# A change to a kernel

A Trainium2 kernel in raw Bass. Each change is traced through the code before it is run; then its result is given, and at the end why.

## The inputs

From the reference program:

~~~python
D_MODEL = 1024
BATCH = 1
SEQ = 256
DEPTH = 2
DEC_BATCH = 1
DEC_SEQ = 1024
PAST_LEN = 256
GRID_W = 64
N_HEADS = 16
HEAD_DIM = D_MODEL // N_HEADS
WIN_H = 8
WIN_W = 16
Q_BW = WIN_W
KEY_BW = 2 * WIN_W
CTX_QBLOCK = 128
D_FF = ((8 * D_MODEL // 3 + 255) // 256) * 256
N_BANDS = 16
PE_DIM = 1 + 2 * N_BANDS
FILT_W = 64
MOD_SHIFT = 0.05
DECAY_MIN = math.log(1e2) / 1.5
DECAY_MAX = math.log(1e2) / 0.3
N_HY = (DEPTH + 1) // 2
N_NA = DEPTH // 2
ALPHA = (2 * DEPTH) ** 0.25
BETA = (8 * DEPTH) ** -0.25
LN_EPS = 1e-5
kernel_name = "hyena_natten_deepnorm_dit_step"
_drawn_inputs = setup_inputs
def setup_inputs(seed: int = 0) -> dict:
    key = jax.random.key(seed)
    ks = iter(jax.random.split(key, 40))
    f32 = jnp.float32
    def nrm(shape, scale):
        return jax.random.normal(next(ks), shape, f32) * scale
    D = D_MODEL
    return {
        "x_prompt": nrm((BATCH, SEQ, D), 1.0),
        "x_sample": nrm((DEC_BATCH, DEC_SEQ, D), 1.0),
        "cache_k": nrm((DEC_BATCH, N_NA, N_HEADS, PAST_LEN, HEAD_DIM), 1.0),
        "cache_v": nrm((DEC_BATCH, N_NA, N_HEADS, PAST_LEN, HEAD_DIM), 1.0),
        "c": nrm((DEC_BATCH, D), 1.0),
        "c_ctx": nrm((D,), 1.0),
        "ada_w": nrm((DEPTH, D, 6 * D), 0.5 * D ** -0.5),
        "ada_b": nrm((DEPTH, 6 * D), 0.02),
        "ln1_g": 1.0 + nrm((DEPTH, D), 0.02),
        "ln1_b": nrm((DEPTH, D), 0.02),
        "ln2_g": 1.0 + nrm((DEPTH, D), 0.02),
        "ln2_b": nrm((DEPTH, D), 0.02),
        "ffn_w_in": nrm((DEPTH, D, 2 * D_FF), D ** -0.5),
        "ffn_w_out": nrm((DEPTH, D_FF, D), BETA * D_FF ** -0.5),
        "hy_w_in": nrm((N_HY, D, 3 * D), D ** -0.5),
        "hy_sconv_w": nrm((N_HY, 3, 3 * D), 3 ** -0.5),
        "hy_sconv_b": nrm((N_HY, 3 * D), 0.02),
        "hy_pe_w1": nrm((N_HY, PE_DIM, FILT_W), PE_DIM ** -0.5),
        "hy_pe_b1": nrm((N_HY, FILT_W), 0.02),
        "hy_pe_w2": nrm((N_HY, FILT_W, FILT_W), FILT_W ** -0.5),
        "hy_pe_b2": nrm((N_HY, FILT_W), 0.02),
        "hy_pe_w3": nrm((N_HY, FILT_W, 2 * D), FILT_W ** -0.5),
        "hy_sin_freq": 1.0 + nrm((N_HY, 2, FILT_W), 0.1),
        "hy_decay": jax.random.uniform(next(ks), (N_HY, 2 * D), f32, DECAY_MIN, DECAY_MAX),
        "hy_bias": nrm((N_HY, D), 1.0),
        "hy_w_out": nrm((N_HY, D, D), BETA * D ** -0.5),
        "na_w_qkv": nrm((N_NA, D, 3 * D), D ** -0.5),
        "na_rpb": nrm((N_NA, N_HEADS, 2 * WIN_H - 1, 2 * WIN_W - 1), 0.1),
        "na_w_out": nrm((N_NA, D, D), BETA * D ** -0.5),
    }
def setup_inputs(seed=0):
    import zlib
    import numpy as np
    out = dict(_drawn_inputs(seed))
    spreads = {}
    factors = {'cache_k': 8.0, 'cache_v': 7.547, 'na_rpb': 64.0}
    for name, (base, spread) in spreads.items():
        noise = np.random.default_rng([zlib.crc32(name.encode()), seed]).standard_normal(out[name].shape)
        drawn = base * np.exp(spread * noise) if base else spread * noise
        out[name] = __import__('jax').numpy.asarray(drawn.astype(out[name].dtype))
    for name, factor in factors.items():
        out[name] = (out[name] * factor).astype(out[name].dtype)
    return out
~~~

## The kernel

This version passes the check below. Parts that the changes do not touch are left out, as marked.

~~~python
import concourse.bass as bass
from concourse import mybir
from collections import namedtuple
from contextlib import ExitStack
import math
import numpy as np
F32 = mybir.dt.float32
F32R = mybir.dt.float32r
BF16 = mybir.dt.bfloat16
ALU = mybir.AluOpType
ACT = mybir.ActivationFunctionType
AX = mybir.AxisListType
D = 1024
KT = D // 128
LS, LP = 1024, 256
TOK = LS + LP
# ... lines 17 to 20 left out
NH, HD = 16, 64
# ... lines 22 to 29 left out
RPB_H, RPB_W = 23, 63
# ... lines 31 to 34 left out
E_FILT, E_IN, E_FWD, E_INV, E_OUT, E_FFN, E_QKV = 10, 24, 9, 24, 8, 6 * FC, 24
def hyena_natten_step(nc, t):
    ctx = ExitStack()
    with ctx:
        names = [0]
        def sb(name, shape, dt=F32, where=ctx):
            names[0] += 1
            return where.enter_context(nc.sbuf_tensor(f"{name}_{names[0]}", shape, dt))
        def sem(name, where=ctx):
            names[0] += 1
            if where is ctx:
                return ctx.enter_context(nc.semaphore(f"{name}_{names[0]}"))
            handle = nc.alloc_semaphore(f"{name}_{names[0]}")
            stage_sems.append(handle)
            return handle
# ... lines 50 to 58 left out
        base_w = (nc.sbuf_base + 31) // 32 * 32
# ... lines 60 to 73 left out
        eps = sb("eps", [128, 8])[:, 0:1]
        base_a = (nc.sbuf_base + 31) // 32 * 32
        a_h = sb("a_hi", [128, KT, TOK], F32R)
        a_l = sb("a_lo", [128, KT, TOK], F32R)
        def dram(name, shape):
            return nc.dram_tensor(name, shape, F32).ap()
# ... lines 80 to 83 left out
        q_d = dram("q_d", (2, 8, 128, TOK))
        k_d = dram("k_d", (2, 8, 128, 1536))
        v_d = dram("v_d", (TOK, 8, 2, 128))
        vc_d = dram("vc_d", (8, 128, 2, 2, 128))
# ... lines 88 to 93 stand in the diff
            if c >= 2:
                sp.wait_ge(w_split, at(c - 1, i, n))
            sp.dma_start(raw[:, c % 2, 0:width], src).then_inc(w_loaded[c % 2], 16)
        def split_hi(act, c, i=None, n=0, width=1024, used=None):
# ... lines 98 to 103 left out
            act.activation(wh[:, s, 0:width], raw[:, s, 0:width], ACT.Copy).then_inc(w_hi, 1)
        def split_lo(pool, c, i=None, n=0, width=1024):
            s = c % 2
            pool.wait_ge(w_hi, at(c + 1, i, n))
            pool.tensor_tensor(wl[:, s, 0:width], raw[:, s, 0:width], wh[:, s, 0:width].bitcast(F32),
                               ALU.subtract).then_inc(w_split, 1)
# ... lines 110 to 117 left out
        def wsrc(w):
            return t["w_all"][w, :, :]
# ... lines 120 to 139 left out
        with stage() as st:
            ei = E_FILT
            base = (nc.sbuf_base + 31) // 32 * 32
            sb("arena_f", [128, 25600], F32, st)
            def place(name, at_byte, shape, dt=F32):
                return nc.alloc_sbuf_tensor_at(f"{name}_f", shape, dt, offset=at_byte).ap()
# ... lines 146 to 170 left out
            acc_a = place("ada_acc", REST + 18432, [128, 24, 2])
# ... lines 172 to 174 left out
            pg = [st.enter_context(nc.psum_tensor(f"ps_in{g}", [128, 1536], F32)) for g in range(2)]
            pt = st.enter_context(nc.psum_tensor("ps_tr", [128, 512], F32))
            pa = st.enter_context(nc.psum_tensor("ps_ad", [128, 512], F32))
            m_in, c_in, hdb_ok, mlp_mm, arg_ok, dve_s, hd_ok = [
                sem(n, st) for n in ("m_in", "c_in", "hdb_ok", "mlp_mm", "arg_ok", "dve_s", "hd_ok")]
# ... lines 180 to 192 left out
            TR = ((0, 4, pt), (4, 8, pa), (8, 10, pt))
# ... lines 194 to 213 left out
            def _(sp):
# ... lines 215 to 288 left out
            def _(pool):
# ... lines 290 to 325 left out
            def _(act):
# ... lines 327 to 399 left out
                def high(i, cc, r):
                    b0, b1, src = TR[r]
# ... lines 402 to 407 left out
                for i in range(4):
                    for cc in range(2):
                        for role in range(3):
# ... lines 411 to 416 left out
                            if role == 0:
                                act.wait_ge(tr, 1 + i * 6 + 3 * cc)
                                dst = za
                            elif role == 1:
                                act.wait_ge(x0_out, 1 + i * 32 + 16 * cc)
                                dst = zb
                            else:
                                act.wait_ge(s_out, i * 32 + (16 * cc + 16))
                                act.wait_ge(fold, i * 2 + (cc + 1))
                                dst = zb
# ... lines 427 to 431 left out
            def _(dve):
# ... lines 433 to 505 left out
                def low(i, cc, r):
                    b0, b1, src = TR[r]
# ... lines 508 to 522 left out
                for i in range(4):
                    for cc in range(2):
                        for role in range(3):
# ... lines 526 to 529 left out
                            z, src = (za, zb, zb)[role], pg[j % 2]
# ... lines 531 to 561 left out
            def _(pe):
# ... lines 563 to 581 left out
                def transform(s):
# ... lines 583 to 591 left out
                    ntaps, first = (4, (0, 4)) if j < 8 else (1, (8, 9))
# ... lines 593 to 625 left out
                def transposes(r):
                    b0, b1, dst = TR[r]
# ... lines 628 to 653 left out
        ef0, e0 = e0, e0 + E_FWD
        w0 = e0
        with stage() as st:
            base = (nc.sbuf_base + 31) // 32 * 32
            sb("arena_c", [128, 25600], F32, st)
            def place(name, at_byte, shape, dt=F32):
                return nc.alloc_sbuf_tensor_at(f"{name}_c", shape, dt, offset=base + at_byte).ap()
# ... lines 661 to 673 left out
            b_in, bh_ok, bl_ok, sx_in, an_ok, yp_ok, ya, yb2, g_ok, ah_ok, al_ok = [
                sem(n, st) for n in ("b_in", "bh_ok", "bl_ok", "sx_in", "an_ok", "yp_ok", "ya", "yb", "g_ok", "ah_ok", "al_ok")]
# ... lines 676 to 684 left out
            def _(sp):
                def load_y(n):
                    if n < E_INV:
                        c, w = e0 + n, entry_width(n)
                        if c >= 2:
                            sp.wait_ge(w_split, c - 1)
                        src = y_d[n % 3, 0:w // 128, :, n // 3 * 128:n // 3 * 128 + 128].rearrange("f p n -> p f n")
                        sp.dma_start(raw[:, c % 2, 0:w].rearrange("p (f n) -> p f n", n=128), src).then_inc(w_loaded[c % 2], 16)
                    else:
                        load_entry(sp, e0 + n, wsrc(w0 + n - E_INV))
                def load_inverse(n):
                    if n:
                        sp.wait_ge(bl_ok, n)
# ... lines 698 to 706 stand in the diff
                        load_y(1)
                    for hf in range(2):
                        sp.wait_ge(y_ok, 2 * f + hf + 1)
# ... lines 710 to 715 stand in the diff
                    sp.wait_ge(y_out[hf], 320)
                for c in range(8):
                    if c >= 2:
# ... lines 719 to 724 left out
            def _(pool):
                for f in range(10):
                    if f < 7:
                        split_lo(pool, ef0 + 2 + f)
# ... lines 729 to 731 left out
                    for hf in range(2):
                        pool.wait_ge(pr_ok, 2 * f + hf + 1)
# ... lines 734 to 741 left out
            def _(act):
# ... lines 743 to 770 left out
            def _(dve):
# ... lines 772 to 817 left out
            def _(pe):
                for f in range(9):
# ... lines 820 to 822 left out
                    if f < 8:
                        for pm in range(2):
                            first = 4 * ((pm + f) % 2)
# ... lines 826 to 840 left out
                for c in range(8):
                    out = pi[c % 2]
                    for j in range(3):
                        pe.wait_ge(w_split, e0 + 3 * c + j + 1)
# ... lines 845 to 848 left out
                        if j < 2:
                            use = [2 * f + (f + j) % 2 for f in range(8)]
                            last = products(pe, e0 + 3 * c + j, [
                                (f, ib_h[:, u, :], ib_l[:, u, :], out[:, 512 * j:512 * j + 512])
                                for f, u in enumerate(use)], ((0, 512),))
# ... lines 854 to 858 left out
                        last.then_inc(w_used, 1)
        e0 += E_INV
# ... lines 861 to 878 stand in the diff
                        src = t["cache_kt"][8 * n:8 * n + 8, :, :].rearrange("(a h) d k -> (h d) a k", h=2)
                        dst = zf[:, n, 0:1024].rearrange("p (a k) -> p a k", k=256)
                    else:
                        src = t["cache_v"][4 * n - 8:4 * n - 4, :, :, :].rearrange("a k b d -> k a (b d)")
                        dst = zf[:, n - 2, 0:1024].rearrange("p (a k) -> p a k", k=256)
                    sp.dma_start(dst, src).then_inc(c_in[n % 2], 16)
                def cache_out(n):
                    for hl, x in enumerate((vwh, vwl)):
                        if n < 2:
                            sp.dma_start(k_d[hl, 4 * n:4 * n + 4, :, TOK:1536].rearrange("a p k -> p a k"),
                                         x[:, n, :].bitcast(F32).rearrange("p (a k) -> p a k", k=256)).then_inc(c_out, 16)
                        else:
                            for blk in range(2):
                                sp.dma_start(vc_d[4 * n - 8:4 * n - 4, :, blk, hl, :].rearrange("a k d -> k a d"),
                                             x[:, n, :].bitcast(F32).rearrange("p (a b d) -> p a b d", a=4, b=2)[:, :, blk, :]
                                             ).then_inc(c_out, 16)
# ... lines 895 to 905 left out
                def tile(i, j, kind):
                    n = 8 * kind + j
                    sp.wait_ge(zl_ok, i * 2 + (n + 1))
                    for hl, x in enumerate((zh, zl)):
                        if kind == 0:
                            sp.dma_start(q_d[hl, i * 2 + j, :, :], x[:, j, :].bitcast(F32)).then_inc(z_out[j], 16)
                        else:
                            sp.dma_start(k_d[hl, i * 2 + j, :, 0:TOK], x[:, j, :].bitcast(F32)).then_inc(z_out[j], 16)
                    if kind:
                        sp.dma_start(t["nk"][i * 2 + j, :, :], zf[:, j, LS:TOK]).then_inc(z_out[j], 16)
                with sp.Fori(0, 4) as i:
                    for j in range(2):
                        load_entry(sp, e0 + 3 + j, wsrc(i * 2 + (e0 + 3 + j - wsh)), i, 2)
                        tile(i, j, 0)
                with sp.Fori(0, 3) as i:
                    for j in range(2):
                        load_entry(sp, e0 + 11 + j, wsrc(i * 2 + (e0 + 11 + j - wsh)), i, 2)
                        tile(i, j, 1)
                for c in range(EV + 1, EV + 10):
# ... lines 925 to 940 stand in the diff
                for n in range(4):
                    pool.wait_ge(ch_ok, n + 1)
                    pool.tensor_tensor(vwl[:, n, :], zf[:, n % 2, 0:1024], vwh[:, n, :].bitcast(F32),
# ... lines 944 to 947 left out
                for k in range(KT):
                    pool.wait_ge(w_hi, EV + k + 1)
                    pool.tensor_tensor(vwl[:, k, :], raw[:, (EV + k) % 2, :], vwh[:, k, :].bitcast(F32),
                                       ALU.subtract).then_inc(w_split, 1)
                for j in range(2):
                    split_lo(pool, EV + 8 + j)
            def qkv_act(act):
                act.sem_inc(z_out[0], 1)
                act.sem_inc(z_out[1], 1)
                act.wait_ge(y_out, 16 * 24)
                for n in range(4):
                    act.wait_ge(c_in[n % 2], 16 * (n // 2) + 16)
                    act.activation(vwh[:, n, :], zf[:, n % 2, 0:1024], ACT.Copy).then_inc(ch_ok, 1)
                def tile(i, j, kind):
# ... lines 962 to 971 left out
                    if kind == 0:
                        act.activation(blocked(zh[:, j, 0:LS]), zf[:, j, 0:LS].rearrange("p (r j c) -> p r j c", j=4, c=16),
                                       ACT.Copy)
                        act.activation(zh[:, j, LS:TOK], zf[:, j, LS:TOK], ACT.Copy).then_inc(zh_ok, 1)
                    else:
                        act.activation(zh[:, j, :], zf[:, j, :], ACT.Copy).then_inc(zh_ok, 1)
# ... lines 978 to 985 left out
                act.wait_ge(c_out, 16 * 12)
                for k in range(KT):
                    c = EV + k
                    act.wait_ge(w_loaded[c % 2], 16 * (c // 2) + 16)
                    act.activation(vwh[:, k, :], raw[:, c % 2, :], ACT.Copy).then_inc(w_hi, 1)
                tile(3, 0, 1)
                tile(3, 1, 1)
                for n in range(20):
# ... lines 994 to 999 stand in the diff
                        act.wait_ge(z_out[1], 1 + 32 * 4 + 48 * 4)
                    elif m >= 2 and h == 0:
# ... lines 1002 to 1009 stand in the diff
                    dve.wait_ge(zh_ok, i * 2 + (n + 1))
                    if kind == 0:
                        dve.tensor_tensor(blocked(zl[:, j, 0:LS]), zf[:, j, 0:LS].rearrange("p (r j c) -> p r j c", j=4, c=16),
                                          blocked(zh[:, j, 0:LS].bitcast(F32)), ALU.subtract)
                        dve.tensor_tensor(zl[:, j, LS:TOK], zf[:, j, LS:TOK], zh[:, j, LS:TOK].bitcast(F32),
                                          ALU.subtract).then_inc(zl_ok, 1)
                    else:
                        dve.tensor_tensor(zl[:, j, :], zf[:, j, :], zh[:, j, :].bitcast(F32),
# ... lines 1018 to 1022 left out
                for n in range(20):
                    m, h = n // 2, n % 2
                    dve.wait_ge(vh_ok, n + 1)
# ... lines 1026 to 1033 stand in the diff
                pe.wait_ge(n2.acc, 24)
                for j in range(2):
                    pe.wait_ge(w_split, e0 + j + 1)
                    if j:
                        pe.wait_ge(n2.s2_ok, 21)
                    for ci in range(2):
                        pe.wait_ge(n2.lo, 8 * ci + 8)
                        products(pe, e0 + j, [(k, a_h[:, k, :], a_l[:, k, :], pg[j]) for k in range(KT)],
# ... lines 1042 to 1048 left out
                with pe.Fori(0, 7) as i:
                    for j in range(2):
                        pe.wait_ge(w_split, i * 2 + (e0 + j + 3))
                        pe.wait_ge(zf_ok, i * 2 + (j + 1))
                        products(pe, e0 + j, [(k, a_h[:, k, :], a_l[:, k, :], pg[j]) for k in range(KT)],
                                 CHUNKS).then_inc(w_used, 1)
                for n in range(20):
                    m, h = n // 2, n % 2
                    if n >= 2:
                        pe.wait_ge(vl_ok, n - 1)
                    if n == 2:
                        pe.sem_inc(w_used, 8)
# ... lines 1061 to 1067 stand in the diff
                    last.then_inc(v_mm, 1)
            return qkv_sp, qkv_pool, qkv_act, qkv_dve, qkv_pe
        def stage_rest(layer, e0):
            ef = e0 + E_OUT
            eq = ef + E_FFN
            last_layer = layer == 1
# ... lines 1074 to 1080 stand in the diff
                s1 = place("sum_x", 40960, [128, TOK])
                s2 = place("sum_xx", 46080, [128, TOK])
                cb = place("silu_c", 40960, [128, 2, 1024])
                sg = place("hid", 51200, [128, TOK])
                aw = place("ada_w", 56320, [128, 1024])
                hh = place("hid_hi", 60416, [128, 2, 2, TOK], F32R)
                hl = place("hid_lo", 80896, [128, 2, 2, TOK], F32R)
                aw2 = place("ada_w2", 60416, [128, 1024])
                cb0 = place("silu_c0", 80896, [128, 2, 1024])
                diag = place("diag", 78848, [128, 4, 128])
                xm = place("xm2", 95232, [128, 2, 512])
                xm_e = place("xm_end", 51200, [128, 2, 512])
# ... lines 1093 to 1103 stand in the diff
                xs_ok, coef1, coef2, xa_ok, y_out = [sem(n, st) for n in ("xs_ok", "coef1", "coef2", "xa_ok", "y_out")]
                silu, gated, hh_ok, hl_ok, out_mm, out_ok = [
                    sem(n, st) for n in ("silu", "gated", "hh_ok", "hl_ok", "out_mm", "out_ok")]
                hl_e = sem("hl_e", st)
                cb_in, cb_ok, aw_in, ad_ok, aw_in2, ad_ok2, md_ok, md_r = [
                    sem(n, st) for n in ("cb_in", "cb_ok", "aw_in", "ad_ok", "aw_in2", "ad_ok2", "md_ok", "md_r")]
                aw_in = [aw_in, sem("aw_in1", st)]
# ... lines 1111 to 1114 left out
                n1, n2 = [NORM(u, e, *[sem(f"n{v}_{f}", st) for f in NORM._fields[2:]])
# ... lines 1116 to 1143 left out
                def _(sp):
                    src = t["x"] if layer == 0 else x_d
# ... lines 1146 to 1205 left out
                def _(pe):
                    def stat(ln, ci):
                        c0, c1 = CHUNKS[chunk(ln, ci)]
                        tiles = width(ln, ci) // 128
                        done = adds(ln, pos(ln, 7, ci)) + 1
# ... lines 1211 to 1247 left out
                    def first(j, ci):
# ... lines 1249 to 1338 left out
                def _(act):
# ... lines 1340 to 1364 left out
                    def final(ci, ks):
                        c0, c1 = CHUNKS[order2[ci]]
                        for k in ks:
                            act.wait_ge(n2.xn, 8 * ci + k + 1)
                            act.activation(xt[:, k, c0:c1], xt[:, k, c0:c1], ACT.Identity, scale=ln_p[:, 4 * layer + 2, k:k + 1],
                                           bias=ln_p[:, 4 * layer + 3, k:k + 1]).then_inc(xa_ok, 1)
                    for k in range(KT):
# ... lines 1372 to 1374 left out
                        else:
                            act.activation(xt[:, k, :], xt[:, k, :], ACT.Identity, scale=axs[:, 0, k:k + 1],
                                           bias=axs[:, 1, k:k + 1]).then_inc(xs_ok, 1)
# ... lines 1378 to 1409 left out
                    def step_in(i, e, r):
                        for k in range(2):
# ... lines 1412 to 1425 left out
                            if r is None:
                                for n in range(4 * k, 4 * k + 4):
                                    act.activation(xt[:, n, :], xt[:, n, :], ACT.Identity, scale=axs[:, 0, n:n + 1],
                                                   bias=axs[:, 1, n:n + 1]).then_inc(xa_ok, 1)
# ... lines 1430 to 1458 left out
                def _(pool):
# ... lines 1460 to 1533 left out
                def _(dve):
# ... lines 1535 to 1698 left out
        stage_rest(0, e0)
        e0 += E_OUT + E_FFN
        e0 += E_QKV
# ... lines 1702 to 1717 stand in the diff
            ps_o = st.enter_context(nc.psum_tensor("ps_o", [128, 512], F32))
# ... lines 1719 to 1725 stand in the diff
            block = st.enter_context(nc.Block())
            def unit(u):
                hh, n = u % U // 10, u % 10
                return (hh, n // 2, n % 2) if n < 8 else (hh, None, n - 8)
# ... lines 1730 to 1733 left out
            def unit_at(i, c):
                return i * U + c
# ... lines 1736 to 1752 left out
            def views(a, i, g):
                hh, j, _ = unit(2 * g)
                rows = slice(64 * hh, 64 * hh + 64)
                if j is None:
                    return a[rows, i, LS:TOK], ps_o[rows, 0:256]
                return grid(a[rows, i, 0:LS], 0, 16, 16 * j, 16), ps_o[rows, 0:256].rearrange("p (r c) -> p r c", c=16)
# ... lines 1759 to 1764 left out
                for g in range(1, G + 1):
                    step(7, g, True)
            def scored(g, last):
# ... lines 1768 to 1788 stand in the diff
                        for r in range(4):
                            sp.dma_start(vt[32 * r:32 * r + 32, 4 * n:4 * n + 4, :, :].rearrange("p b s d -> p b (s d)").bitcast(F32),
                                         v[r, BANDS[n]:BANDS[n] + 32, :, :]).then_inc(v_in[n], 16)
                    elif n == 4:
                        sp.dma_start(vt[:, 16 + 4 * (pair % 2):18 + 4 * (pair % 2), :, :].bitcast(F32), vc_d[pair, :, :, :, :]).then_inc(v_in[4 + pair % 2], 16)
# ... lines 1794 to 1850 stand in the diff
                def turn_local(i, u):
                    pe.wait_ge(pn_ok, unit_at(i, u + 1))
                    if u >= 2:
                        pe.wait_ge(ll_ok, local_at(i, locals_before(u - 1)))
                    for b in range(3):
                        last = turn(ps_l[u % 2][:, 128 * b:128 * b + 128], u, 2 + b)
                    last.then_inc(tl_mm, 1)
                def turn_ctx(i, g):
                    if g:
                        pe.wait_ge(lc_ok, group_at(i, g))
                    for half in range(2):
                        pe.wait_ge(pn_ok, unit_at(i, 2 * g + half + 1))
# ... lines 1863 to 1865 left out
                def mix(i, g):
                    hh, j, _ = unit(2 * g)
# ... lines 1868 to 1907 left out
            def _(act):
                def exps(i, u):
                    p, q = pb[:, u % U % 4, 0:width(u)], stat[:, u % 4, :]
                    act.wait_ge(sm_ok, unit_at(i, u + 1))
                    act.activation(p, p, ACT.Exp, scale=-1.0, bias=q[:, 0:1], accum_out=q[:, 1:2]).then_inc(p_exp, 1)
                def high_local(i, u):
# ... lines 1914 to 1916 left out
                    act.activation(p_loc(pth, u), ps_l[u % 2][:, 0:384].rearrange("p (b n) -> p b n", n=128),
                                   ACT.Copy).then_inc(hl_ok, 1)
                def high_ctx(i, g):
# ... lines 1920 to 1922 left out
                    act.activation(p_ctx(pth, g), ps_c[:, :].rearrange("p (b n) -> p b n", n=128),
                                   ACT.Copy).then_inc(hc_ok, 1)
                def out_high(i, g):
                    act.wait_ge(pv_mm, group_at(i, PV0 + g + 1))
# ... lines 1927 to 1936 stand in the diff
                    turned = not (last and g == G)
                    if turned and local(2 * g):
# ... lines 1939 to 1951 left out
            def _(pool):
                def bias_mask(i, u):
                    if not local(u):
                        return
# ... lines 1956 to 1963 stand in the diff
                                       backwards(bias[:, hh, 4 * half:4 * half + 12, 31 - x:63 - x]),
                                       ALU.subtract).then_inc(bm_ok, 1)
                def norm(i, u):
                    p = pb[:, u % U % 4, 0:width(u)]
                    pool.wait_ge(rr_ok, unit_at(i, u + 1))
                    pool.sem_inc(turn, 1)
# ... lines 1970 to 1976 stand in the diff
                    bias_mask(0, 3)
                    norm(0, 1)
                def step(i, g, last):
                    for half in range(2):
                        if not (last and g >= G - 2):
                            bias_mask(i, 2 * g + 4 + half)
                        if scored(g, last):
                            norm(i, 2 * g + 2 + half)
                run(pool, prologue, step)
            @block.vector
            def _(dve):
                def minima(i, u):
                    w = width(u)
                    dve.wait_ge(s_mm, unit_at(i, u + 1))
                    if local(u):
                        dve.wait_ge(bm_ok, local_at(i, locals_before(u) + 1))
                    else:
                        dve.wait_ge(bm_ok, local_at(i, locals_before(u)))
# ... lines 1995 to 2013 left out
                def out_low(i, g):
                    dve.wait_ge(oh_ok, group_at(i, g + 1))
                    dst, src = views(a_l, i, g)
# ... lines 2017 to 2047 left out
def host_layout(inputs):
# ... lines 2049 to 2069 left out
    rows = np.concatenate([g["ada_w"][0][:, 2048:], g["ada_w"][1]], 1).T.reshape(80, 128, 1024)
# ... lines 2071 to 2135 left out
    rpb = np.zeros((NH, RPB_H * RPB_W + RPB_W), f)
    rpb[:, :RPB_H * RPB_W].reshape(NH, RPB_H, RPB_W)[:, 4:19, 16:47] = g["na_rpb"][0]
    out["rpb"] = rpb[:, ::-1]
    mask = np.zeros((2, 3, 8, 16, 12, 32), f)
    for half in range(2):
# ... lines 2141 to 2166 left out
~~~

## The check

Each version is built for the chip and then run in the instruction-level simulator with its race detector on. The run must end, and the outputs must be finite and agree with the reference within bounds. A version can fail by a data race, a semaphore race, a deadlock, NaN or inf, wrong values, a read of memory that it has not written, or a refusal by the build. The simulator fills memory that was never written with NaN and refuses most reads of bytes that still belong to an earlier tile.

## Change 1, to the kernel above

~~~diff
--- before.py
+++ after.py
@@ -88,6 +88,7 @@
         x_d = dram("x_d", (KT, 128, TOK))
         w_loaded = [sem("w_loaded0"), sem("w_loaded1")]
         w_hi, w_split, w_used = sem("w_hi"), sem("w_split"), sem("w_used")
+        v_out = [sem("v_out0"), sem("v_out1")]
         def at(c, i=None, n=0):
             return c if i is None or n == 0 else i * n + c
         def load_entry(sp, c, src, i=None, n=0, width=1024):
@@ -698,9 +699,9 @@
                     src = t["inv"][n // 2, :, 1024 * (n % 2):1024 * (n % 2) + 1024] if n < 8 else t["inv_p"]
                     sp.dma_start(ist[:, :], src).then_inc(b_in, 16)
                 load_inverse(0)
+                load_entry(sp, ef0 + 2, wsrc(ef0 + 2))
+                load_entry(sp, ef0 + 3, wsrc(ef0 + 3))
                 for f in range(10):
-                    if f < 7:
-                        load_entry(sp, ef0 + 2 + f, wsrc(ef0 + 2 + f))
                     if f == 8:
                         sp.wait_ge(y_out[0], 256)
                         load_y(0)
@@ -710,6 +711,8 @@
                         for pm in range(2):
                             g, n = ((pm + f) % 2, f) if f < 8 else (2, 2 * (f - 8) + pm)
                             sp.dma_start(y_d[g, n, :, 512 * hf:512 * hf + 512], yb[:, hf, pm, :]).then_inc(y_out[hf], 16)
+                        if hf == 0 and f < 5:
+                            load_entry(sp, ef0 + 4 + f, wsrc(ef0 + 4 + f))
                         if hf == 0 and f < 8:
                             load_inverse(f + 1)
                 for hf in range(2):
@@ -861,18 +864,39 @@
         wsh = E_INV
         NORM = namedtuple("NORM", "units ends prod acc sq s2_ok s1_ok stat cst sd rc dg bc xc xn hi xm_ok lo")
         ORDER = (2, 0, 1)
+        def first_att(place):
+            return (place("q_hl0", 92672, [128, 2, TOK], F32R), place("k_hl0", 70144, [128, 1536], F32R),
+                    place("mask", 65536, [128, 6, 384], BF16),
+                    nc.alloc_sbuf_tensor_at(names_of("rpb_t"), [128, 2, 16, RPB_W], F32, offset=base_w).ap())
+        def names_of(name):
+            names[0] += 1
+            return f"{name}_{names[0]}"
+        def load_qk(sp, q, k, pair, hh, q_done, k_done):
+            rows = slice(64 * hh, 64 * hh + 64)
+            for hl in range(2):
+                for half in range(2):
+                    sp.dma_start(q[64 * half:64 * half + 64, hl, :].bitcast(F32), q_d[hl, pair, rows, :]).then_inc(q_done, 16)
+            for hl in range(2):
+                sp.dma_start(k[64 * hl:64 * hl + 64, :].bitcast(F32), k_d[hl, pair, rows, :]).then_inc(k_done, 16)
+        def load_bias(sp, bias, pair, hh, done):
+            for r in range(8):
+                table = t["rpb"][pair * 2 + hh, :]
+                src = bass.AP(table.tensor, table.offset + ((r + 1) * RPB_W - 15), [[1, 16], [1, 16 * RPB_W]])
+                sp.dma_start(bias[16 * r:16 * r + 16, hh, :, :].rearrange("p a b -> p (a b)"), src).then_inc(done, 16)
         def qkv_parts(st, e0, place, pg, px, n2, y_out):
             vwh, vwl = [place(n, 32768 * b, [128, KT, D], F32R) for b, n in enumerate(("vw_hi", "vw_lo"))]
             zf = place("z_f32", 65536, [128, 2, TOK])
             zh, zl = [place(n, 75776 + 10240 * b, [128, 2, TOK], F32R) for b, n in enumerate(("z_hi", "z_lo"))]
-            zv = [x[:, :, :].rearrange("p a b -> p (a b)")[:, 0:2048].rearrange("p (n s d) -> p n s d", s=2, d=128)
-                  for x in (zh, zl)]
+            zv = [place(f"z_v{n}", 76288 + 8192 * n, [128, 8, 2, 128], F32R) for n in range(2)]
             pv = [px[:, 0:512], px[:, 512:1024]]
             c_in, z_out = [[sem(f"{n}{j}", st) for j in range(2)] for n in ("c_in", "z_out")]
             ch_ok, cl_ok, c_out, zf_ok, zh_ok, zl_ok, v_mm, vh_ok, vl_ok, vf_ok = [
                 sem(n, st) for n in ("ch_ok", "cl_ok", "c_out", "zf_ok", "zh_ok", "zl_ok", "v_mm", "vh_ok", "vl_ok", "vf_ok")]
-            v_out = [sem("v_out0", st), sem("v_out1", st)]
+            q_e, k_e, b_e, ms_in, ms_ok = [sem(n, st) for n in ("q_e", "k_e", "b_e", "ms_in", "ms_ok")]
             EV = e0 + 16
+            VM = (8, 9, 0, 1, 2, 3, 4, 5, 6, 7)
+            att = first_att(place)
+            m_raw = nc.alloc_sbuf_tensor_at("mask_raw", [128, 768], F32, offset=base_w + 4096).ap()
             def qkv_sp(sp):
                 def cache_in(n):
                     if n < 2:
@@ -925,16 +949,28 @@
                     load_entry(sp, c, wsrc(c - wsh))
                 tile(3, 0, 1)
                 tile(3, 1, 1)
-                for m in range(10):
-                    sp.wait_ge(vl_ok, 2 * m + 2)
-                    sp.dma_start(v_d[128 * m:128 * m + 128, :, :, :], zv[m % 2].bitcast(F32)).then_inc(v_out[m % 2], 16)
-                    if m >= 8:
-                        sp.wait_ge(vf_ok, 2 * m - 14)
-                        sp.dma_start(t["nv"][128 * m - LS:128 * m - LS + 128, :], zf[:, m % 2, 0:1024]).then_inc(c_out, 16)
-                sp.wait_ge(c_out, 16 * 14)
-                for j in range(2):
-                    sp.wait_ge(v_out[j], 16 * 5)
-                    sp.wait_ge(z_out[j], 1 + 32 * 4 + 48 * 4)
+                q0, k0, mask, bias = att
+                for n, m in enumerate(VM):
+                    sp.wait_ge(vl_ok, 2 * n + 2)
+                    sp.dma_start(v_d[128 * m:128 * m + 128, :, :, :], zv[n % 2].bitcast(F32)).then_inc(v_out[n % 2], 16)
+                    if n < 2:
+                        sp.wait_ge(vf_ok, 2 * n + 2)
+                        sp.dma_start(t["nv"][128 * m - LS:128 * m - LS + 128, :], zf[:, n, 0:1024]).then_inc(c_out, 16)
+                    if n == 2:
+                        for j in range(2):
+                            sp.wait_ge(z_out[j], 1 + 32 * 4 + 48 * 4)
+                        sp.wait_ge(c_out, 16 * 14)
+                        load_qk(sp, q0, k0, 0, 0, q_e, k_e)
+                        sp.wait_ge(w_split, EV + 10)
+                        load_bias(sp, bias, 0, 0, b_e)
+                    if 3 <= n < 6:
+                        if n > 3:
+                            sp.wait_ge(ms_ok, n - 3)
+                        sp.dma_start(m_raw[:, :], t["mask"].rearrange("p a b -> p (a b)")[:, 768 * (n - 3):768 * (n - 2)]
+                                     ).then_inc(ms_in, 16)
+                sp.wait_ge(q_e, 64)
+                sp.wait_ge(k_e, 32)
+                sp.wait_ge(b_e, 128)
             def qkv_pool(pool):
                 pool.wait_ge(y_out, 16 * 24)
                 pool.wait_ge(n2.bc, 3)
@@ -994,6 +1030,11 @@
                     m, h = n // 2, n % 2
                     if n in (4, 6):
                         split_hi(act, EV + 6 + n // 2)
+                    if n in (12, 14, 16):
+                        c = n // 2 - 6
+                        act.wait_ge(ms_in, 16 * c + 16)
+                        act.activation(att[2].rearrange("p a b -> p (a b)")[:, 768 * c:768 * c + 768], m_raw[:, :],
+                                       ACT.Copy).then_inc(ms_ok, 1)
                     act.wait_ge(v_mm, n + 1)
                     if n == 0:
                         act.wait_ge(z_out[0], 1 + 32 * 4 + 48 * 4)
@@ -1002,8 +1043,8 @@
                         act.wait_ge(v_out[m % 2], 16 * (m // 2))
                     act.activation(zv[m % 2][:, 4 * h:4 * h + 4, 0, :],
                                    pv[h][:, :].rearrange("p (n d) -> p n d", d=128), ACT.Copy).then_inc(vh_ok, 1)
-                    if m >= 8:
-                        act.activation(zf[:, m % 2, 512 * h:512 * h + 512], pv[h][:, :], ACT.Copy).then_inc(vf_ok, 1)
+                    if m < 2:
+                        act.activation(zf[:, m, 512 * h:512 * h + 512], pv[h][:, :], ACT.Copy).then_inc(vf_ok, 1)
             def qkv_dve(dve):
                 def tile(i, j, kind):
                     n = 8 * kind + j
@@ -1026,8 +1067,8 @@
                     if n == 0:
                         dve.wait_ge(z_out[0], 1 + 32 * 4 + 48 * 4)
                         dve.wait_ge(z_out[1], 1 + 32 * 4 + 48 * 4)
-                    if m >= 8:
-                        dve.wait_ge(vf_ok, n - 15)
+                    if m < 2:
+                        dve.wait_ge(vf_ok, n + 1)
                     dve.tensor_tensor(zv[m % 2][:, 4 * h:4 * h + 4, 1, :], pv[h][:, :].rearrange("p (n d) -> p n d", d=128),
                                       zv[m % 2][:, 4 * h:4 * h + 4, 0, :].bitcast(F32), ALU.subtract).then_inc(vl_ok, 1)
             def qkv_pe(pe):
@@ -1061,7 +1102,8 @@
                     for k in range(KT):
                         if n == 0:
                             pe.wait_ge(w_split, EV + k + 1)
-                        xh, xl = a_h[:, k, 128 * m:128 * m + 128], a_l[:, k, 128 * m:128 * m + 128]
+                        c0 = 128 * VM[m]
+                        xh, xl = a_h[:, k, c0:c0 + 128], a_l[:, k, c0:c0 + 128]
                         for term, (x, w) in enumerate(((xh, vwh), (xh, vwl), (xl, vwh))):
                             last = pe.matmul(pv[h][:, :], x, w[:, k, 512 * h:512 * h + 512],
                                              start=k == 0 and term == 0, stop=k == KT - 1 and term == 2)
@@ -1074,7 +1116,7 @@
             with stage() as st:
                 order2 = ORDER
                 base = nc.sbuf_base
-                sb("arena", [128, 25344], F32, st)
+                sb("arena", [128, 25728], F32, st)
                 def place(name, at_byte, shape, dt=F32):
                     return nc.alloc_sbuf_tensor_at(f"{name}_l{layer}", shape, dt, offset=base + at_byte).ap()
                 xt = place("x_t", 0, [128, KT, TOK])
@@ -1093,11 +1135,11 @@
                 a_f = nc.alloc_sbuf_tensor_at(f"a_hi_f32_l{layer}", [128, KT, TOK], F32, offset=base_a).ap()
                 tail = CHUNKS[order2[2]][0]
                 diag_e = a_f[:, 0:4, 768:896]
-                cm = sb("st_in", [128, 16], F32, st)
-                cv = sb("st_var", [128, 8], F32, st)
-                cd = sb("st_sd", [128, 8], F32, st)
-                cr = sb("st_r", [128, 8], F32, st)
-                acc_a = sb("ada_acc", [128, 10, 2], F32, st)
+                cm = place("st_in", 101376, [128, 16])
+                cv = place("st_var", 101440, [128, 8])
+                cd = place("st_sd", 101472, [128, 8])
+                cr = place("st_r", 101504, [128, 8])
+                acc_a = place("ada_acc", 101536, [128, 10, 2])
                 pg = [st.enter_context(nc.psum_tensor(f"ps_r{layer}{g}", [128, 1536], F32)) for g in range(2)]
                 px = st.enter_context(nc.psum_tensor(f"ps_x{layer}", [128, 1024], F32))
                 x_in = [sem(f"x_in{k}", st) for k in range(KT)]
@@ -1702,16 +1744,19 @@
         with stage() as st:
             U, G = 20, 10
             PV0, OL0 = 1, 1
-            qq = sb("q_hl", [128, 2, 2, TOK], F32R, st)
-            kk = sb("k_hl", [128, 2, 1536], F32R, st)
-            vt = sb("v_hl", [128, 24, 2, 128], F32R, st)
-            bias = nc.alloc_sbuf_tensor_at("rpb_t", [128, 2, 16, RPB_W], F32, offset=base_w).ap()
-            bm = sb("bias_m", [128, 2, 640], F32, st)
-            pb = sb("probs", [128, 4, 640], F32, st)
-            pth = sb("pt_hi", [128, 22, 128], F32R, st)
-            ptl = sb("pt_lo", [128, 22, 128], F32R, st)
-            mask = sb("mask", [128, 6, 384], BF16, st)
-            stat = sb("stat", [128, 4, 4], F32, st)
+            base = nc.sbuf_base
+            sb("arena", [128, 25728], F32, st)
+            def place(name, at_byte, shape, dt=F32):
+                return nc.alloc_sbuf_tensor_at(names_of(name), shape, dt, offset=base + at_byte).ap()
+            vt = place("v_hl", 0, [128, 24, 2, 128], F32R)
+            pb = place("probs", 24576, [128, 4, 640])
+            pth = place("pt_hi", 34816, [128, 22, 128], F32R)
+            ptl = place("pt_lo", 46080, [128, 22, 128], F32R)
+            bm = place("bias_m", 57344, [128, 2, 640])
+            stat = place("stat", 62464, [128, 4, 4])
+            q0, k0, mask, bias = first_att(place)
+            qq = [q0, place("q_hl1", 76288, [128, 2, TOK], F32R)]
+            kk = [k0, place("k_hl1", 86528, [128, 1536], F32R)]
             ps_s = [st.enter_context(nc.psum_tensor(f"ps_s{b}", [128, 1024], F32)) for b in range(2)]
             ps_l = [st.enter_context(nc.psum_tensor(f"ps_l{b}", [128, 512], F32)) for b in range(2)]
             ps_c = st.enter_context(nc.psum_tensor("ps_c", [128, 512], F32))
@@ -1719,7 +1764,7 @@
             kq_in = [sem("kq_in0", st), sem("kq_in1", st)]
             b_in = [sem("bias_in0", st), sem("bias_in1", st)]
             v_in = [sem(f"v_in{n}", st) for n in range(8)]
-            m_in, mk_ok, bm_ok, turn, turn_v = [sem(n, st) for n in ("m_in", "mk_ok", "bm_ok", "turn", "turn_v")]
+            bm_ok, turn, turn_v = [sem(n, st) for n in ("bm_ok", "turn", "turn_v")]
             s_mm, sm_ok, p_exp, rr_ok, pn_ok = [sem(n, st) for n in ("s_mm", "sm_ok", "p_exp", "rr_ok", "pn_ok")]
             tl_mm, tc_mm, hl_ok, hc_ok, ll_ok, lc_ok, pv_mm, oh_ok, ol_ok = [
                 sem(n, st) for n in ("tl_mm", "tc_mm", "hl_ok", "hc_ok", "ll_ok", "lc_ok", "pv_mm", "oh_ok", "ol_ok")]
@@ -1768,21 +1813,6 @@
                 return not (last and g >= G - 1)
             @block.sync
             def _(sp):
-                def load_qk(pair, hh):
-                    rows = slice(64 * hh, 64 * hh + 64)
-                    for hl in range(2):
-                        for half in range(2):
-                            sp.dma_start(qq[64 * half:64 * half + 64, hh, hl, :].bitcast(F32),
-                                         q_d[hl, pair, rows, :]).then_inc(kq_in[hh], 16)
-                    for hl in range(2):
-                        sp.dma_start(kk[64 * hl:64 * hl + 64, hh, :].bitcast(F32),
-                                     k_d[hl, pair, rows, :]).then_inc(kq_in[hh], 16)
-                def load_bias(pair, hh):
-                    for r in range(8):
-                        table = t["rpb"][pair * 2 + hh, :]
-                        src = bass.AP(table.tensor, table.offset + ((r + 1) * RPB_W - 15), [[1, 16], [1, 16 * RPB_W]])
-                        sp.dma_start(bias[16 * r:16 * r + 16, hh, :, :].rearrange("p a b -> p (a b)"),
-                                     src).then_inc(b_in[hh], 16)
                 def load_v(pair, n):
                     if n < 4:
                         v = v_d[0:LS, pair, :, :].rearrange("(b r c) s d -> r c b (s d)", r=4, c=GW)
@@ -1794,57 +1824,51 @@
                     else:
                         sp.dma_start(vt[:, 18 + 4 * (pair % 2):20 + 4 * (pair % 2), :, :].rearrange("p b s d -> p b (s d)").bitcast(F32),
                                      v_d[LS:TOK, pair, :, :].rearrange("(b k) s d -> k b (s d)", k=128)).then_inc(v_in[6 + pair % 2], 16)
-                load_qk(0, 0)
-                flat = t["mask"].rearrange("p a b -> p (a b)")
-                for n in range(2):
-                    if n:
-                        sp.wait_ge(mk_ok, 1)
-                    sp.dma_start(pb[:, :, :].rearrange("p a b -> p (a b)")[:, 0:1152],
-                                 flat[:, 1152 * n:1152 * n + 1152]).then_inc(m_in, 16)
-                    if n == 0:
-                        load_bias(0, 0)
+                for j in range(2):
+                    sp.wait_ge(v_out[j], 16 * 5)
                 for n in (0, 4, 1, 2, 3, 5):
                     load_v(0, n)
-                load_qk(0, 1)
-                load_bias(0, 1)
+                load_qk(sp, qq[1], kk[1], 0, 1, kq_in[1], kq_in[1])
+                load_bias(sp, bias, 0, 1, b_in[1])
                 for i in range(1, 8):
                     if i >= 2:
                         sp.wait_ge(pv_mm, group_at(i, PV0 - G))
                     load_v(i, 4)
                     load_v(i, 5)
                     sp.wait_ge(s_mm, unit_at(i, 10 - U))
-                    load_qk(i, 0)
+                    load_qk(sp, qq[0], kk[0], i, 0, kq_in[0], kq_in[0])
                     sp.wait_ge(bm_ok, local_at(i, 8 - 16))
-                    load_bias(i, 0)
+                    load_bias(sp, bias, i, 0, b_in[0])
                     for n in range(3):
                         sp.wait_ge(pv_mm, group_at(i, PV0 + 6 + n - G))
                         load_v(i, n)
                     sp.wait_ge(s_mm, unit_at(i, 20 - U))
-                    load_qk(i, 1)
+                    load_qk(sp, qq[1], kk[1], i, 1, kq_in[1], kq_in[1])
                     sp.wait_ge(bm_ok, local_at(i, 16 - 16))
                     sp.wait_ge(pv_mm, group_at(i, PV0 + 9 - G))
                     load_v(i, 3)
-                    load_bias(i, 1)
+                    load_bias(sp, bias, i, 1, b_in[1])
             @block.tensor
             def _(pe):
                 def scores(i, u):
                     hh, j, half = unit(u)
-                    if u % 10 == 0:
-                        pe.wait_ge(kq_in[hh], i * 96 + (96 * (u // U) + 96))
+                    first = i * 96 + 96 * (u // U) + 96 * hh
+                    if u % 10 == 0 and first:
+                        pe.wait_ge(kq_in[hh], first)
                     if u >= 2:
                         pe.wait_ge(sm_ok, unit_at(i, u - 1))
                     out = ps_s[u % 2]
                     c0 = LS + 128 * half if j is None else 256 * j + 128 * half
                     if j is None:
-                        parts = ((out[:, 0:256], kk[:, hh, LS:TOK]),)
+                        parts = ((out[:, 0:256], kk[hh][:, LS:TOK]),)
                     else:
-                        k = kk[:, hh, 0:LS]
-                        parts = ((out[:, 0:256], kk[:, hh, TOK:1536]),
+                        k = kk[hh][:, 0:LS]
+                        parts = ((out[:, 0:256], kk[hh][:, TOK:1536]),
                                  (out[:, 256:512].rearrange("p (r c) -> p r c", c=32), grid(k, 4 * half, 8, BANDS[j], 32)),
                                  (out[:, 512:640].rearrange("p (r c) -> p r c", c=32), grid(k, 4 * half + 8, 4, BANDS[j], 32)))
                     for dst, keys in parts:
                         for hl in range(2):
-                            last = pe.matmul(dst, qq[:, hh, hl, c0:c0 + 128], keys, start=hl == 0, stop=hl == 1)
+                            last = pe.matmul(dst, qq[hh][:, hl, c0:c0 + 128], keys, start=hl == 0, stop=hl == 1)
                     last.then_inc(s_mm, 1)
                 def turn(dst, u, b):
                     return pe.transpose(dst, pb[:, u % U % 4, 128 * b:128 * b + 128], ident[:, :])
@@ -1927,10 +1951,7 @@
                     dst, src = views(a_h, i, g)
                     act.activation(dst, src, ACT.Copy).then_inc(oh_ok, 1)
                 def prologue():
-                    for n in range(2):
-                        act.wait_ge(m_in, 16 * n + 16)
-                        act.activation(mask[:, :, :].rearrange("p a b -> p (a b)")[:, 1152 * n:1152 * n + 1152],
-                                       pb[:, :, :].rearrange("p a b -> p (a b)")[:, 0:1152], ACT.Copy).then_inc(mk_ok, 1)
+                    act.activation(stat[:, 0, 3:4], eps[:, :], ACT.Exp)
                     exps(0, 0)
                     exps(0, 1)
                 def step(i, g, last):
@@ -1956,8 +1977,9 @@
                     hh, j, half = unit(u)
                     if u >= 2:
                         pool.wait_ge(sm_ok, unit_at(i, u - 1))
-                    if u % 10 == 0:
-                        pool.wait_ge(b_in[hh], i * 128 + (128 * (u // U) + 128))
+                    first = i * 128 + 128 * (u // U) + 128 * hh
+                    if u % 10 == 0 and first:
+                        pool.wait_ge(b_in[hh], first)
                     x = BIAS_X[j]
                     pool.tensor_tensor(bm[:, u % 2, 256:640].rearrange("p (r c) -> p r c", c=32),
                                        mask[:, 3 * half + BIAS_T[j], :].rearrange("p (r c) -> p r c", c=32),
@@ -1970,7 +1992,6 @@
                     pool.tensor_scalar(p, p, stat[:, u % 4, 2:3], 1.0, ALU.mult, ALU.mult).then_inc(pn_ok, 1)
                 def prologue():
                     pool.memset(bm[:, :, 0:256], 0.0)
-                    pool.wait_ge(mk_ok, 2)
                     for u in range(3):
                         bias_mask(0, u)
                     norm(0, 0)
~~~

### Trace

1. Hunks in order.
   - `v_out` becomes a kernel-wide pair.
   - Forward transform: `load_entry` for ef0+2 and ef0+3 is hoisted; the others follow `y_d` stores.
   - New `first_att`, `load_qk`, `load_bias`. `zv` gets byte places. New `q_e, k_e, b_e, ms_in, ms_ok`, `VM`, `m_raw`.
   - `qkv_sp` tail: V tiles in order `VM`; q0, k0, bias and mask are loaded early. ACT converts the mask at n = 12, 14, 16. `vf_ok` moves to m < 2. PE columns follow `VM`.
   - The arena grows to 25728 words and holds `cm..acc_a`. Attention uses `place`, split `qq`/`kk`, later waits and an Exp in the ACT prologue.

2. Forward-stage loads. The old loop loaded ef0+2 to ef0+8. The new code loads ef0+2 and ef0+3, then ef0+4+f for f = 0..4: the same seven, in order. Can it hang? The load of ef0+3 waits `w_split` ≥ ef0+2, met by entries up to ef0+1. Pool starts this stage at ef0+2, so those came earlier. At f=0, ef0+4 needs ef0+2 split; Pool issues that `split_lo` before its `pr_ok` wait of the same f. At f=4, ef0+8 needs ef0+6, which is Pool's f=4 split. `load_y(0)` at f=8 has c = ef0+9 and waits for ef0+7's split. Slots alternate as before. No cycle in the printed lines.

3. Byte map relative to the arena.
   - mask 65536 + 4608 = 70144; k0 + 6144 = 76288.
   - zv0 76288..84480, zv1 84480..92672.
   - q0 92672 + 10240 = 102912 = 25728·4.
   - Attention: vt ends 24576, pb 34816, pth 46080, ptl 57344, bm 62464, stat 62528; q1 76288..86528, k1 86528..92672. No overlap.
   - `cm` 101376..101440, cv to 101472, cd to 101504, cr to 101536, acc_a to 101616. `hl` ends at 101376.

   The largest printed arena was 102400, so the peak grows 512 bytes. The other totals are left out. Both stages take the same `nc.sbuf_base`, so q0, k0 and mask keep their addresses.

4. Do the zv writes hit live z data? zv1 spans the end of zh and part of zl. ACT and DVE wait at n=0 for `z_out[0]` and `z_out[1]` at 1 + 128 + 192. Each z store required `zl_ok`, hence DVE's read of zh was over. That closes it.

5. `VM` = (8, 9, 0..7). At n=0, PE's `c0` is 1024; SP stores v_d rows 1024.. and nv rows 0... At n=1, nv rows are 128... At n=9, rows 896... All sides agree. SP asks `vf_ok` ≥ 2 and 4. DVE waits `vf_ok` n+1 for n = 0..3, so it reads the bank after ACT's second copy. For later n it waits `vh_ok`. PE reuses the bank after `vl_ok` n−1.

6. Early loads at SP n=2. k0 overwrites zf and the end of zh; q0 overwrites zl's end, `xm` and `cm..acc_a`. SP has waited all of `z_out` and `c_out` ≥ 224 (12 cache stores plus 2 nv), so DMA readers of zf and the writers of q_d, k_d are finished. The coefficients fed normalised tiles that PE multiplied before these stores, after `n2.acc` and `n2.lo`. Their internal lines are left out, yet the printed chain puts them upstream.

7. Bias and mask staging. bias hh0 occupies base_w..+4032, and `m_raw` +4096..+7168: disjoint. Could weight staging there still be read? SP waits `w_split` ≥ EV+10, after the last `split_lo`, which itself follows ACT's high split. Bias occupied 8064 bytes there already while the next stage's split weights were kept, so the final wh/wl pair cannot be what it covers. Exact allocation lines are left out.

8. Can step 7's wait hang? It needs ACT `split_hi` at n=4 and n=6. ACT n=4 needs `v_out[0]` ≥ 16 (SP n=0), and n=6 splits before its own `v_out[1]` wait. PE's `w_used` increment comes at n=2. All precede SP's block. At ACT n=12, `ms_in` ≥ 16 comes from SP n=3, which needs only `vl_ok` 8. SP n=4 issues its v store, then waits `ms_ok` 1. ACT n=12 then finds `v_out[0]` ≥ 48 from SP n = 0, 2, 4. At n=14, `ms_in` 32 comes from SP n=4. SP n=5 stores V, waits `ms_ok` 2, loads the last piece; ACT n=16 takes 48. Every wait is met.

9. Mask contents: 3·768 = 2304 = 6·384. ACT writes bf16 over zf only after `ms_in` 16, issued after `c_out` 224. Each refill of `m_raw` follows `ms_ok`. The operands are SBUF, fp32 to bf16, ordinary for ScalarE.

10. Stage crossing. SP ends with q_e 64 (four DMAs), k_e 32 (two), b_e 128 (eight). V stores may still read zv. Who writes 76288..92672 next? Only the q1 and k1 DMAs, after SP waits `v_out[j]` ≥ 80 with five stores each. The same wait guards v_d reads. The Trainium skill's DMA page says only the full increment proves the data landed, and 80 is the full count of each semaphore. Engine work across stages rests on the block boundary, as the attention overwrites already did.

11. Attention waits. For pair p, hh0 loads now bring `kq_in[0]` to 96p, as pair 0 counted on q_e/k_e; hh1 gives 96p+96. `first` is 96(i + u//U) + 96hh: u=0 at i=0 gives 0, skipped; u=20 at i=0 gives 96; u=10 gives 96. Bias is the same with 128. If the loop over pairs is a runtime loop, `first` is an expression and is tested for truth. Acceptance of that test is builder behaviour not printed, noted as residual risk.

12. Removed mask staging. `mk_ok` guarded pb and mask; neither is staged in attention now, so the guard has nothing left to cover. The new Exp writes `stat[:, 0, 3:4]` from eps; printed users take columns 0, 1, 2. DVE's hidden lines could use column 3, which stays undecided.

13. Weighing: no certain fault found. The riskiest access is the early q0/k0 load over zf, zl and the coefficients, closed by `sp.wait_ge(c_out, 16 * 14)` and both `z_out` waits. The forecast is a pass, with doubt left on the hidden stat lines and the truth test.

Verdict before the run: it passes the check (chance of passing: 80 in 100).

### Result

The version read memory that it had not written, or went out of bounds.

~~~text
RuntimeError: Attempt to read data for sbuf tensor q_hl0_192_16729 (id: 104) accessed memory that's potentially conflicting with
  - q_hl0_l0_6927 (line 1121, 
~~~

## Trying a fix

The message, cut after its first entry, names two tensors for the same bytes: `q_hl0_l0_6927`, made at line 1121 by the `place` of `stage_rest`, and `q_hl0_192_16729`, made by attention. `qkv_parts` calls `first_att(place)` and `load_qk` writes `q0` through the first tensor. Attention calls `first_att` again, gets a new tensor at offset 92672, and `scores` reads it at u = 0, pair 0, with no write through it. Equal addresses do not transfer ownership: the bytes still belong to the writer. The added attention line `q0, k0, mask, bias = first_att(place)` sets this off. A repair can hand the same four tensors to both stages. `k0`, `mask` and the hh = 0 half of `bias` have the same slip, so mending `first_att` itself covers all four.

~~~diff
--- before.py
+++ after.py
@@ -865,8 +865,12 @@
         NORM = namedtuple("NORM", "units ends prod acc sq s2_ok s1_ok stat cst sd rc dg bc xc xn hi xm_ok lo")
         ORDER = (2, 0, 1)
+        att_tiles = []
         def first_att(place):
-            return (place("q_hl0", 92672, [128, 2, TOK], F32R), place("k_hl0", 70144, [128, 1536], F32R),
+            if not att_tiles:
+                att_tiles.extend((
+                    place("q_hl0", 92672, [128, 2, TOK], F32R), place("k_hl0", 70144, [128, 1536], F32R),
                     place("mask", 65536, [128, 6, 384], BF16),
-                    nc.alloc_sbuf_tensor_at(names_of("rpb_t"), [128, 2, 16, RPB_W], F32, offset=base_w).ap())
+                    nc.alloc_sbuf_tensor_at(names_of("rpb_t"), [128, 2, 16, RPB_W], F32, offset=base_w).ap()))
+            return att_tiles
         def names_of(name):
             names[0] += 1
~~~

The second call now returns the tensors that the early DMAs and the ACT mask copies wrote, so the pair 0 reads of q0, k0, mask and bias meet their own bytes. Offsets, counts and the arena total stay the same. The risks are that a placed tensor may not outlive its stage, and that a race or wrong value was hidden behind the refusal. The message shows the bytes still owned by the earlier tensor after the crossing, which favours a pass. Chance of passing: 87 in 100.

The patched version passed the check.

The pass confirms that one set of tensors for both stages cures the fault for the check, and that the placed tensors outlive their stage; it was not run on a chip. The program's addresses, order and counts stay as they were, so the patch only quiets the check: the instructions do the same work on the same bytes. The patch gives up nothing of the change, neither the early loads nor the mask staging. `k0`, `mask` and `bias` get the same cure from this one place, though no run tested each alone.

## Why change 1 failed

The rule is in the stated check: most reads of bytes that still belong to an earlier tile are refused, and they belong to the tensor that wrote them, whatever the address. Before the change, attention allocated `qq`, `kk`, `mask` and `bias` once and filled them itself, so writer and reader shared a tensor. A chip reads by address and would find the same bytes (not run).

On a chip. Only the checker objects to this; by the code and the pages no harm to the result on a chip follows (not run).

The trace in hindsight. Step 3 went wrong. It closed the hand-over with "q0, k0 and mask keep their addresses" and assumed that equal bytes suffice. Asking who writes the new `q0` before `scores(0, 0)` gives no one. Step 11 found that `first` is 0 there and stopped at the count, without asking under which tensor the data had arrived. Step 10 counted the early loads as complete and likewise did not ask under which tensor they would be read.

Step 6 says `c_out` ≥ 224 is 12 cache stores plus 2 nv. The recount agrees: 2·2 for n < 2 and 2·4 for n = 2, 3 give 12, and 14·16 = 224. The arena in step 3, 25728·4 = 102912, also holds. Step 6 misplaces one overlap: k0 covers 70144..76288 and zh starts at 75776, so k0 overwrites the first 512 bytes of zh, not its end; the `z_out` waits cover those bytes all the same. Step 11's doubt about the truth test of `first` did not come true, since the patched version keeps `if u % 10 == 0 and first` and passed. Step 12's doubt about column 3 of `stat` brought no failure either.

To carry over. When a load is moved into an earlier stage and its consumer stays in a later one, check that both use the same tensor handle; a fresh allocation at the same address makes this checker refuse most reads through it, unless the bytes are written again through it first.
